# A change to a kernel

A Trainium2 kernel in raw Bass. Each change is traced through the code before it is run; then its result is given, and at the end why.

## The inputs

From the reference program:

~~~python
D_MODEL = 1024
BATCH = 1
SEQ = 512
DEPTH = 1
DEC_BATCH = 1
DEC_SEQ = 32
PAST_LEN = 512
CHUNK = 64
MIX_WIDTH = D_MODEL
WIDTH_A = MIX_WIDTH // 2
WIDTH_B = MIX_WIDTH - WIDTH_A
IN_COLS = 3 * WIDTH_A + 2 * WIDTH_B
CONV_A = 3
CONV_B = 31
N_KEYS = 128
N_EXPERTS = N_KEYS * N_KEYS
PEER_HEADS = 8
PEER_TOPK = 16
D_KEY = 128
PEER_BLOCK = 128
EPS = 1e-6
kernel_name = 'hymba_style_conv_hybrid_peer_stream_step'
_drawn_inputs = setup_inputs
def setup_inputs(seed: int = 0) -> dict:
    key = jax.random.key(seed)
    ks = jax.random.split(key, 20)
    f32 = jnp.float32
    def nrm(k, shape, scale):
        return jax.random.normal(k, shape, f32) * scale
    def gain(k, shape):
        return 1.0 + 0.05 * jax.random.normal(k, shape, f32)
    return {
        'x_prompt': nrm(ks[0], (BATCH, SEQ, D_MODEL), 1.0),
        'x_sample': nrm(ks[1], (DEC_BATCH, DEC_SEQ, D_MODEL), 1.0),
        'cache_conv_a': nrm(ks[2], (DEPTH, DEC_BATCH, CONV_A - 1, WIDTH_A), 1.0),
        'cache_conv_b': nrm(ks[3], (DEPTH, DEC_BATCH, CONV_B - 1, WIDTH_B), 1.0),
        'norm_mix_g': gain(ks[4], (DEPTH, D_MODEL)),
        'w_in': nrm(ks[5], (DEPTH, D_MODEL, IN_COLS), D_MODEL ** -0.5),
        'conv_a_w': nrm(ks[6], (DEPTH, CONV_A, WIDTH_A), CONV_A ** -0.5),
        'conv_b_w': nrm(ks[7], (DEPTH, CONV_B, WIDTH_B), CONV_B ** -0.5),
        'conv_b_b': nrm(ks[8], (DEPTH, WIDTH_B), 0.02),
        'conv_norm_g': gain(ks[9], (DEPTH, WIDTH_B)),
        'conv_norm_b': nrm(ks[10], (DEPTH, WIDTH_B), 0.02),
        'out_norm_a_g': gain(ks[11], (DEPTH, WIDTH_A)),
        'out_norm_b_g': gain(ks[12], (DEPTH, WIDTH_B)),
        'w_out': nrm(ks[13], (DEPTH, MIX_WIDTH, D_MODEL), MIX_WIDTH ** -0.5),
        'norm_ffn_g': gain(ks[14], (DEPTH, D_MODEL)),
        'w_q': nrm(ks[15], (DEPTH, D_MODEL, PEER_HEADS * 2 * D_KEY), D_MODEL ** -0.5),
        'sub_keys': nrm(ks[16], (DEPTH, PEER_HEADS, 2, N_KEYS, D_KEY), D_KEY ** -0.5),
        'u_experts': nrm(ks[17], (DEPTH, N_EXPERTS, D_MODEL), D_MODEL ** -0.5),
        'v_experts': nrm(ks[18], (DEPTH, N_EXPERTS, D_MODEL), PEER_HEADS ** -0.5),
        'final_norm_g': gain(ks[19], (D_MODEL,)),
    }
def setup_inputs(seed=0):
    import zlib
    import numpy as np
    out = dict(_drawn_inputs(seed))
    spreads = {}
    factors = {'conv_norm_b': 3.316}
    for name, (base, spread) in spreads.items():
        noise = np.random.default_rng([zlib.crc32(name.encode()), seed]).standard_normal(out[name].shape)
        drawn = base * np.exp(spread * noise) if base else spread * noise
        out[name] = __import__('jax').numpy.asarray(drawn.astype(out[name].dtype))
    for name, factor in factors.items():
        out[name] = (out[name] * factor).astype(out[name].dtype)
    return out
~~~

## The kernel

This version passes the check below. Parts that the changes do not touch are left out, as marked.

~~~python
from contextlib import ExitStack
import concourse.bass as bass
from concourse import mybir
F32 = mybir.dt.float32
F32R = mybir.dt.float32r
U32 = mybir.dt.uint32
I32 = mybir.dt.int32
F16 = mybir.dt.float16
ALU = mybir.AluOpType
ACT = mybir.ActivationFunctionType
AX_X = mybir.AxisListType.X
P = 128
D = 1024
KC = D // P
T_PROMPT, T_SAMPLE = 512, 32
T = T_PROMPT + T_SAMPLE
HALF = T // 2
WIDTH = 512
WC = WIDTH // P
TAPS_A, TAPS_B = 3, 31
HIST_A, HIST_B = TAPS_A - 1, TAPS_B - 1
PAD_A = 2 * HIST_A + T
PAD_B = 2 * HIST_B + T
HEADS, TOPK, NKEYS = 8, 16, 128
TILES = (T + P - 1) // P
EPS = 1e-6
RING = 4
N_IN, N_OUT, N_Q = 5 * WC, KC, 2 * HEADS
N_U = NKEYS
GROUP = 8
GROUPS = NKEYS // GROUP
N_V = GROUPS * KC
FIRST_OUT = N_IN
FIRST_Q = FIRST_OUT + N_OUT
FIRST_U = FIRST_Q + N_Q
FIRST_V = FIRST_U + N_U
N_UNITS = FIRST_V + N_V
GATE_UP = 2.0 ** 14
GT = 32
GTS = T // GT
BATCH = 4
BATCHES = GT // BATCH
U_BEFORE = 10
U_AFTER = N_U // RING - U_BEFORE - GTS
PARAMS = {}
N_PARAMS = 0
# ... lines 47 to 51 left out
CACHE_A = WC * 2 * HIST_A
N_CACHE = CACHE_A + WC * 2 * HIST_B
def build(nc, stream, x_t, params, sub_keys, y_t, caches):
    gates_dram = nc.dram_tensor("gates_dram", (GTS, P, NKEYS, GT), F32, kind="Internal").ap()
    acts_dram = nc.dram_tensor("acts_dram", (N_U, P, T), F32, kind="Internal").ap()
    with ExitStack() as ctx:
        def sb_in(stack, name, shape, dt=F32):
            return stack.enter_context(nc.sbuf_tensor(name, shape, dt))
        def sb(name, shape, dt=F32):
            return sb_in(ctx, name, shape, dt)
        def sem(name):
            return ctx.enter_context(nc.semaphore(name))
        par = sb("par", [P, N_PARAMS])
        hid = sb("hid", [P, KC, T])
        mov_hi = sb("mov_hi", [P, KC, T], F32R)
        mov_lo = sb("mov_lo", [P, KC, T], F32R)
        raw = sb("raw", [P, RING, KC * P])
        w_hi = sb("w_hi", [P, RING, KC * P], F32R)
        w_lo = sb("w_lo", [P, RING, KC * P], F32R)
# ... lines 71 to 75 left out
        std = sb("std", [P, T])
        rstd = sb("rstd", [P, T])
        cache_out = sb("cache_out", [P, N_CACHE])
        mixer = ExitStack()
        proj = sb_in(mixer, "proj", [P, N_IN, T])
# ... lines 81 to 83 left out
        nrm = sb_in(mixer, "nrm", [P, KC, T])
        sq = sb_in(mixer, "sq", [P, KC, T])
# ... lines 86 to 125 left out
        final = ExitStack()
        sq_f = sb_in(final, "sq_f", [P, KC, T])
        y_sb = sb_in(final, "y_sb", [P, KC, T])
        final.close()
        ps_unit = ctx.enter_context(nc.psum_tensor("ps_unit", [P, 4, 512], F32))
        ps_misc = ctx.enter_context(nc.psum_tensor("ps_misc", [P, 4, 512], F32))
        params_in = sem("params_in")
        x_in = sem("x_in")
        keys_in = sem("keys_in")
        raw_in = [sem(f"raw_in{s}") for s in range(RING)]
        hi_made = sem("hi_made")
        lo_made = sem("lo_made")
        unit_done = sem("unit_done")
        act_took = sem("act_took")
        dve_took = sem("dve_took")
        consts_made = sem("consts_made")
        iota_made = sem("iota_made")
        ident_made = sem("ident_made")
        sq_made = sem("sq_made")
        sum_done = sem("sum_done")
        std_made = sem("std_made")
        nrm_made = sem("nrm_made")
        mov_hi_made = sem("mov_hi_made")
        mov_lo_made = sem("mov_lo_made")
        conv_b_made = sem("conv_b_made")
        ya_made = sem("ya_made")
        centred = sem("centred")
        scaled_b = sem("scaled_b")
        silu_made = sem("silu_made")
# ... lines 155 to 175 left out
        def par_col(name, i, n=1):
            return par[:, PARAMS[name] + i:PARAMS[name] + i + n]
        def halves(ap):
            return ap.rearrange("p (a b) -> p a b", a=2)
        def unit_psum(j):
            return ps_unit[:, 2 * (j % 2):2 * (j % 2) + 2, 0:HALF]
        def sum_psum(pair_of_banks):
            return ps_misc[:, 2 * pair_of_banks:2 * pair_of_banks + 2, 0:HALF]
        @block.sync
        def _(sp):
            def load(lap, j):
                if not (isinstance(lap, int) and lap == 0):
                    sp.wait_ge(hi_made, RING * (lap - 1) + j + 1)
                    sp.wait_ge(lo_made, RING * (lap - 1) + j + 1)
                src = stream[bass.ds(RING * lap + j, 1)].rearrange("a p n -> p (a n)")
                sp.dma_start(raw[:, j, :], src).then_inc(raw_in[j], 16)
            def load_acts(half, q):
                for n in (2 * q, 2 * q + 1):
                    sp.wait_ge(act_saved[n], 16 * (half + 1))
                acts = acts_dram[bass.ds(4 * half + 2 * q, 2)].rearrange("e p t -> p e t")
                sp.dma_start(acts_in[:, q], acts).then_inc(acts_back[q], 16)
            def load_gates(pair_lap, s):
                g = gates_dram[:, :, bass.ds(4 * (2 * pair_lap + s), 4), :].rearrange("g p e t -> p g (e t)")
                sp.dma_start(gates_in[:, s].rearrange("p g e t -> p g (e t)"), g).then_inc(gates_back[s], 16)
            sp.dma_start(hid[:], x_t).then_inc(x_in, 16)
            sp.dma_start(par[:], params).then_inc(params_in, 16)
            for j in range(RING):
                load(0, j)
            with sp.Fori(1, FIRST_V // RING - 4) as lap:
                for j in range(RING):
                    load(lap, j)
            sp.wait_ge(g_saved[0], 16 * ((GTS + 1) // 2))
            sp.wait_ge(g_saved[1], 16 * (GTS // 2))
            for s in range(2):
                load_gates(0, s)
                load_acts(0, s)
            with sp.Fori(FIRST_V // RING - 4, FIRST_V // RING) as lap:
                for j in range(RING):
                    load(lap, j)
            sp.wait_ge(prod_made, 2)
            load_acts(1, 0)
            def value_lap(pair_lap, s, gates_too=True):
                v = 8 * pair_lap + 4 * s
                sp.wait_ge(prod_made, v + 4)
                if gates_too:
                    load_gates(pair_lap + 1, s)
                load_acts(2 * pair_lap + s + 1, 1)
                for j in range(RING):
                    if j == 2 and gates_too:
                        sp.wait_ge(prod_made, v + 6)
                        load_acts(2 * pair_lap + s + 2, 0)
                    load(2 * pair_lap + s + FIRST_V // RING, j)
            with sp.Fori(0, GROUPS - 1) as pair_lap:
                value_lap(pair_lap, 0)
                value_lap(pair_lap, 1)
            value_lap(GROUPS - 1, 0, gates_too=False)
            for j in range(RING):
                load(N_UNITS // RING - 1, j)
            sp.wait_ge(y_saved, 16 * KC)
            sp.wait_ge(cache_saved, 16)
        @block.gpsimd
        def _(pool):
            nc.gpsimd.memset(ones[:], 1.0).then_inc(consts_made, 1)
            nc.gpsimd.memset(eps[:], EPS).then_inc(consts_made, 1)
            nc.gpsimd.iota(iota_i[:], [[1, P]], base=0, channel_multiplier=0).then_inc(iota_made, 1)
            nc.gpsimd.memset(ident[:], 0.0).then_inc(ident_made, 1)
            pool.wait_ge(ident_made, 1)
            nc.gpsimd.affine_select(out=ident[:], in_=ident[:], compare_op=ALU.not_equal, fill=1.0, base=0,
                                    pattern=[[-1, P]], channel_multiplier=1).then_inc(ident_made, 1)
            def split_low(lap, j):
                pool.wait_ge(raw_in[j], 16 * (lap + 1))
                pool.wait_ge(hi_made, RING * lap + j + 1)
                if not (isinstance(lap, int) and lap == 0):
                    pool.wait_ge(unit_done, RING * (lap - 1) + j + 1)
                nc.gpsimd.tensor_tensor(w_lo[:, j, :], raw[:, j, :], w_hi[:, j, :].bitcast(F32),
                                        ALU.subtract).then_inc(lo_made, 1)
            for j in range(RING):
                split_low(0, j)
            with pool.Fori(1, N_UNITS // RING) as lap:
                for j in range(RING):
                    split_low(lap, j)
        @block.tensor
        def _(pe):
            def unit(lap, j, hi, lo):
                u = RING * lap + j
                pe.wait_ge(hi_made, u + 1)
                pe.wait_ge(lo_made, u + 1)
                out = unit_psum(j)
                for k in range(KC):
                    for n, (w, m) in enumerate(((w_hi, hi), (w_hi, lo), (w_lo, hi))):
                        for a in range(2):
                            last = nc.tensor.matmul(out[:, a, :], w[:, j, k * P:(k + 1) * P],
                                                    m[:, k, a * HALF:(a + 1) * HALF],
                                                    start=(k == 0 and n == 0), stop=(k == KC - 1 and n == 2))
                last.then_inc(unit_done, 1)
            def channel_sum(src, chunks, to):
                for k in range(chunks):
                    for a in range(2):
                        last = nc.tensor.matmul(sum_psum(to)[:, a, :], ones[:], src(k)[:, a * HALF:(a + 1) * HALF],
                                                start=(k == 0), stop=(k == chunks - 1))
                last.then_inc(sum_done, 1)
            pe.wait_ge(consts_made, 2)
            pe.wait_ge(sq_made, KC)
            channel_sum(lambda k: sq[:, k], KC, 0)
            pe.wait_ge(mov_hi_made, KC)
            pe.wait_ge(mov_lo_made, KC)
            for j in range(RING):
                if j >= 2:
                    pe.wait_ge(act_took, j - 1)
                unit(0, j, mov_hi, mov_lo)
            with pe.Fori(1, N_IN // RING) as lap:
                for j in range(RING):
                    pe.wait_ge(act_took, RING * lap + j - 1)
                    unit(lap, j, mov_hi, mov_lo)
            pe.wait_ge(conv_b_made, WC)
            channel_sum(lambda c: proj[:, 2 * c], WC, 0)
            pe.wait_ge(sq_made, KC + WC)
            channel_sum(lambda c: sq[:, WC + c], WC, 1)
            pe.wait_ge(std_made, 2)
            pe.wait_ge(sq_made, KC + 2 * WC)
            channel_sum(lambda c: sq[:, c], WC, 1)
            pe.wait_ge(sq_made, KC + 3 * WC)
            channel_sum(lambda c: sq[:, c], WC, 0)
            pe.wait_ge(mov_hi_made, 2 * KC)
            pe.wait_ge(mov_lo_made, 2 * KC)
            pe.wait_ge(act_took, N_IN)
            for n in range(N_OUT):
                if n >= 2:
                    pe.wait_ge(dve_took, n - 1)
                unit(FIRST_OUT // RING + n // RING, n % RING, mov_hi, mov_lo)
            pe.wait_ge(sq_made, 2 * KC + 3 * WC)
            channel_sum(lambda k: sq[:, k], KC, 0)
            pe.wait_ge(mov_hi_made, 3 * KC)
            pe.wait_ge(mov_lo_made, 3 * KC)
            pe.wait_ge(dve_took, N_OUT)
            pe.wait_ge(keys_in, 16)
            def head_scores(head, s):
                pe.wait_ge(act_took, N_IN + 2 * head + 2)
                if not (isinstance(head, int) and head == 0):
                    pe.wait_ge(scores_took, head)
                for t in range(TILES):
                    n = min(P, T - t * P)
                    for side in range(2):
                        last = nc.tensor.matmul(ps_misc[0:n, t // 2, (t % 2) * 256 + side * P:(t % 2) * 256 + side * P + P],
                                                q_ring[:, 2 * s + side, t * P:t * P + n],
                                                key_view(head, s, side), start=True, stop=True)
                last.then_inc(scores_done, 1)
            def key_view(head, s, side):
                return keys[:, bass.ds(2 * head + side, 1), :].rearrange("p a n -> p (a n)")
# ... lines 325 to 338 left out
            def u_unit(lap, j):
                pe.wait_ge(act_took, N_IN + N_Q + RING * lap + j - 1)
                unit(FIRST_U // RING + lap, j, mov_hi, mov_lo)
# ... lines 342 to 360 left out
            def gate_batch(tg, b):
                n = BATCHES * tg + b
                pe.wait_ge(hot_made, n + 1)
                if not (isinstance(tg, int) and tg == 0 and b < 4):
                    pe.wait_ge(g_took, n - 3)
                for x in range(BATCH):
                    for m, g in enumerate((gated_hi, gated_lo)):
                        last = nc.tensor.matmul(ps_misc[:, b % 4, x * P:(x + 1) * P], hot_j[:, b % 2, x],
                                                g[:, b % 2, x], start=(m == 0), stop=(m == 1))
                last.then_inc(g_done, 1)
            def gate_group(tg):
                for j in range(RING):
                    gate_batch(tg, 2 * j)
                    gate_batch(tg, 2 * j + 1)
                    u_unit(tg + U_BEFORE, j)
# ... lines 376 to 378 left out
            with pe.Fori(N_U // RING - U_AFTER, N_U // RING) as lap:
                for j in range(RING):
                    u_unit(lap, j)
            def value_group(pair_lap, s):
                g = 2 * pair_lap + s
                pe.wait_ge(prod_made, GROUP * (g + 1))
                for n in range(KC):
                    first = isinstance(pair_lap, int) and pair_lap == 0 and s == 0 and n < 2
                    if not first:
                        pe.wait_ge(dve_took, N_OUT + KC * g + n - 1)
                    unit(FIRST_V // RING + 2 * g + n // RING, n % RING, prod_hi[:, s], prod_lo[:, s])
            pe.wait_ge(act_took, N_IN + N_Q + N_U)
            value_group(0, 0)
            value_group(0, 1)
            with pe.Fori(1, GROUPS // 2) as pair_lap:
                value_group(pair_lap, 0)
                value_group(pair_lap, 1)
            pe.wait_ge(sq_made, 3 * KC + 3 * WC)
            channel_sum(lambda k: sq_f[:, k], KC, 0)
        @block.scalar
        def _(act):
            def split_high(lap, j):
                lap, j = lap + j // RING, j % RING
                act.wait_ge(raw_in[j], 16 * (lap + 1))
                if not (isinstance(lap, int) and lap == 0):
                    act.wait_ge(unit_done, RING * (lap - 1) + j + 1)
                nc.scalar.activation(w_hi[:, j, :], raw[:, j, :], ACT.Copy).then_inc(hi_made, 1)
            def take(lap, j, out, func=ACT.Copy):
                act.wait_ge(unit_done, RING * lap + j + 1)
                nc.scalar.activation(halves(out), unit_psum(j), func).then_inc(act_took, 1)
            def root(n, to, scale):
                act.wait_ge(sum_done, n)
                nc.scalar.activation(halves(std[:]), sum_psum(to), ACT.Sqrt, bias=eps[:], scale=scale).then_inc(std_made, 1)
            def mov_high(n0, chunks):
                for n, k in enumerate(chunks):
                    act.wait_ge(nrm_made, n0 + n + 1)
                    nc.scalar.activation(mov_hi[:, k], nrm[:, k], ACT.Copy).then_inc(mov_hi_made, 1)
            act.wait_ge(x_in, 16)
            act.wait_ge(consts_made, 2)
            for k in range(KC):
                nc.scalar.activation(sq[:, k], hid[:, k], ACT.Square).then_inc(sq_made, 1)
            split_high(0, 0)
            split_high(0, 1)
            root(1, 0, 1.0 / D)
            mov_high(0, range(KC))
            def mix_unit(lap, j, func):
                split_high(lap, j + 2)
                out = proj[:, bass.ds(RING * lap + j, 1)].rearrange("p a t -> p (a t)")
                take(lap, j, out, func)
# ... lines 428 to 430 left out
            with act.Fori(2 * WC // RING, N_IN // RING) as lap:
                for j in range(RING):
                    mix_unit(lap, j, ACT.Copy)
            for c in range(WC):
                act.wait_ge(ya_made, c + 1)
                nc.scalar.activation(sq[:, WC + c], proj[:, 2 * WC + 3 * c], ACT.Square).then_inc(sq_made, 1)
            root(3, 1, 1.0 / WIDTH)
            mov_high(KC, range(WC))
            act.wait_ge(cache_made, 1)
            act.dma_start(caches, cache_out[:]).then_inc(cache_saved, 16)
            for c in range(WC):
                act.wait_ge(centred, c + 1)
                nc.scalar.activation(sq[:, c], proj[:, 2 * c], ACT.Square).then_inc(sq_made, 1)
            root(4, 1, 1.0 / WIDTH)
            for c in range(WC):
                act.wait_ge(scaled_b, c + 1)
                nc.scalar.activation(proj[:, 2 * c + 1], proj[:, 2 * c], ACT.Silu, bias=par_col("conv_norm_b", c),
                                     scale=par_col("conv_norm_g", c)).then_inc(silu_made, 1)
            for c in range(WC):
                act.wait_ge(silu_made, c + 1)
                nc.scalar.activation(sq[:, c], proj[:, 2 * c + 1], ACT.Square).then_inc(sq_made, 1)
            root(5, 0, 1.0 / WIDTH)
            mov_high(KC + WC, range(WC, KC))
            for n in range(N_OUT):
                split_high(FIRST_OUT // RING, n + 2)
                act.wait_ge(dve_took, n + 1)
                nc.scalar.activation(sq[:, n], hid[:, n], ACT.Square).then_inc(sq_made, 1)
            root(6, 0, 1.0 / D)
            mov_high(2 * KC, range(KC))
            def take_scores(head):
                act.wait_ge(scores_done, head + 1)
                for b in range(2):
                    nc.scalar.activation(
                        scores[:, bass.ds(head, 1), 2 * b:2 * b + 2, :].rearrange("p a t n -> p (a t n)"),
                        ps_misc[:, b, :], ACT.Copy)
                nc.scalar.activation(
                    scores[0:T_SAMPLE, bass.ds(head, 1), TILES - 1, :].rearrange("p a n -> p (a n)"),
                    ps_misc[0:T_SAMPLE, 2, 0:2 * NKEYS], ACT.Copy).then_inc(scores_took, 1)
            def q_unit(lap, j):
                split_high(FIRST_Q // RING + lap, j + 2)
                take(FIRST_Q // RING + lap, j, q_ring[:, j])
# ... lines 472 to 484 left out
            def spill(lap, j):
                act.wait_ge(act_took, N_IN + N_Q + RING * lap + j + 1)
                dst = acts_dram[bass.ds(RING * lap + j, 1)].rearrange("a p t -> p (a t)")
                act.dma_start(dst, act_ring[:, j % 2]).then_inc(act_saved[j], 16)
            def u_unit(lap, j, first=False, between=None):
                split_high(FIRST_U // RING + lap, j + 2)
                if not first:
                    act.wait_ge(act_saved[(j + 2) % RING], 16 * (lap + j // 2))
                if between:
                    between()
                take(FIRST_U // RING + lap, j, act_ring[:, j % 2], ACT.Gelu)
                spill(lap, j)
# ... lines 497 to 511 left out
            def take_gates(tg, s, b):
                act.wait_ge(g_done, BATCHES * tg + b + 1)
                nc.scalar.activation(gates[:, s, :, BATCH * b:BATCH * (b + 1)].rearrange("p i t -> p t i"),
                                     ps_misc[:, b % 4, :].rearrange("p (t i) -> p t i", t=BATCH),
                                     ACT.Copy, scale=1.0 / GATE_UP).then_inc(g_took, 1)
            def gate_group(tg, s, first):
                for j in range(RING):
                    def between():
                        if j == 0 and not first:
                            act.wait_ge(g_saved[s], 8 * (tg - s))
                        take_gates(tg, s, 2 * j)
                        take_gates(tg, s, 2 * j + 1)
                    u_unit(U_BEFORE + tg, j, between=between)
                act.wait_ge(g_took, BATCHES * (tg + 1))
                dst = gates_dram[bass.ds(tg, 1)].rearrange("a p i t -> p (a i t)")
                act.dma_start(dst, gates[:, s].rearrange("p i t -> p (i t)")).then_inc(g_saved[s], 16)
# ... lines 528 to 536 left out
            with act.Fori(FIRST_V // RING, N_UNITS // RING - 1) as lap:
                for j in range(RING):
                    split_high(lap, j + 2)
            for j in range(2):
                split_high(N_UNITS // RING - 1, j + 2)
            for n in range(KC):
                act.wait_ge(dve_took, N_OUT + N_V - KC + n + 1)
                nc.scalar.activation(sq_f[:, n], hid[:, n], ACT.Square).then_inc(sq_made, 1)
            root(7, 0, 1.0 / D)
            for k in range(KC):
# ... lines 547 to 549 left out
        def _(dve):
            count = {"n": 0, "loop": 0}
            def step(ins):
                ins.then_inc(dve_step, 1)
                count["n"] += 1
            def settle():
                dve.wait_ge(dve_step, count["n"] + count["loop"])
            def settle_for_max():
                settle()
                dve.sem_inc(dve_step, 1)
                count["n"] += 1
            def norm_chunks(n_std, src, gains, chunks):
                dve.wait_ge(std_made, n_std)
                step(nc.vector.reciprocal(rstd[:], std[:]))
                settle()
                for k in chunks:
                    nc.vector.scalar_tensor_tensor(out=nrm[:, k], in0=src(k), scalar=gains(k), in1=rstd[:],
                                                   op0=ALU.mult, op1=ALU.mult).then_inc(nrm_made, 1)
            def mov_low(n0, chunks):
                for n, k in enumerate(chunks):
                    dve.wait_ge(mov_hi_made, n0 + n + 1)
                    dve.wait_ge(nrm_made, n0 + n + 1)
                    nc.vector.tensor_tensor(mov_lo[:, k], nrm[:, k], mov_hi[:, k].bitcast(F32),
                                            ALU.subtract).then_inc(mov_lo_made, 1)
            dve.wait_ge(params_in, 16)
            nc.vector.memset(pad_a[:, :, 0:HIST_A], 0.0)
            nc.vector.memset(pad_b[:, :, 0:HIST_B], 0.0)
            nc.vector.tensor_copy(pad_a[:, :, HIST_A + T_PROMPT:2 * HIST_A + T_PROMPT],
                                  par_col("hist_a", 0, WC * HIST_A).rearrange("p (c n) -> p c n", c=WC))
            step(nc.vector.tensor_copy(pad_b[:, :, HIST_B + T_PROMPT:2 * HIST_B + T_PROMPT],
                                       par_col("hist_b", 0, WC * HIST_B).rearrange("p (c n) -> p c n", c=WC)))
            dve.wait_ge(x_in, 16)
            norm_chunks(1, lambda k: hid[:, k], lambda k: par_col("mix_g", k), range(KC))
            mov_low(0, range(KC))
            def causal_conv(pad, hist, taps, weight, bias, out, c):
                n = hist + T
                acc = conv[:, 0:n]
                if bias is None:
                    step(nc.vector.tensor_scalar(acc, pad[:, c, 0:n], weight(0), None, ALU.mult))
                else:
                    step(nc.vector.tensor_scalar(acc, pad[:, c, 0:n], weight(0), bias, ALU.mult, ALU.add))
                settle()
                for k in range(1, taps - 1):
                    step(nc.vector.scalar_tensor_tensor(out=acc, in0=pad[:, c, k:k + n], scalar=weight(k), in1=acc,
                                                        op0=ALU.mult, op1=ALU.add))
                    settle()
                for at, to, m in ((0, 0, T_PROMPT), (T_PROMPT + hist, T_PROMPT, T_SAMPLE)):
                    last = nc.vector.scalar_tensor_tensor(
                        out=out[:, to:to + m], in0=pad[:, c, at + taps - 1:at + taps - 1 + m],
                        scalar=weight(taps - 1), in1=conv[:, at:at + m], op0=ALU.mult, op1=ALU.add)
                return last
# ... lines 601 to 609 left out
            for c in range(WC):
# ... lines 611 to 616 left out
                step(causal_conv(pad_a, HIST_A, TAPS_A, lambda k: par_col("conv_a_w", c * TAPS_A + k), None, h, c))
                settle()
                nc.vector.tensor_tensor(h, h, b, ALU.mult).then_inc(ya_made, 1)
            for pad, hist, at in ((pad_a, HIST_A, 0), (pad_b, HIST_B, CACHE_A)):
                out = cache_out[:, at:at + WC * 2 * hist].rearrange("p (c s n) -> p c s n", c=WC, s=2)
                nc.vector.tensor_copy(out[:, :, 0, :], pad[:, :, T_PROMPT:T_PROMPT + hist])
                last = nc.vector.tensor_copy(out[:, :, 1, :], pad[:, :, 2 * hist + T - hist:2 * hist + T])
            last.then_inc(cache_made, 1)
            dve.wait_ge(sum_done, 2)
            mean = conv[:, 0:T]
            step(nc.vector.tensor_scalar(halves(mean), sum_psum(0), 1.0 / WIDTH, None, ALU.mult))
            settle()
            for c in range(WC):
                nc.vector.tensor_tensor(proj[:, 2 * c], proj[:, 2 * c], mean, ALU.subtract).then_inc(centred, 1)
            norm_chunks(2, lambda c: proj[:, 2 * WC + 3 * c], lambda c: par_col("out_a_g", c), range(WC))
            mov_low(KC, range(WC))
            dve.wait_ge(std_made, 3)
            step(nc.vector.reciprocal(rstd[:], std[:]))
            settle()
            dve.wait_ge(centred, WC)
            for c in range(WC):
                nc.vector.tensor_tensor(proj[:, 2 * c], proj[:, 2 * c], rstd[:], ALU.mult).then_inc(scaled_b, 1)
            dve.wait_ge(silu_made, WC)
            norm_chunks(4, lambda k: proj[:, 2 * (k - WC) + 1], lambda k: par_col("out_b_g", k - WC), range(WC, KC))
            mov_low(KC + WC, range(WC, KC))
            for n in range(N_OUT):
                dve.wait_ge(unit_done, FIRST_OUT + n + 1)
                nc.vector.tensor_tensor(halves(hid[:, n]), halves(hid[:, n]), unit_psum(n), ALU.add).then_inc(dve_took, 1)
            dve.wait_ge(dve_took, N_OUT)
            norm_chunks(5, lambda k: hid[:, k], lambda k: par_col("ffn_g", k), range(KC))
            mov_low(2 * KC, range(KC))
            dve.wait_ge(iota_made, 1)
            dve.wait_ge(mov_lo_made, 3 * KC)
            step(nc.vector.tensor_copy(iota[:], iota_i[:]))
            settle()
# ... lines 652 to 654 left out
            LOWEST = -3.0e38
            with dve.Fori(0, HEADS) as head:
                PER_HEAD = 27
# ... lines 658 to 796 left out
            def collect(pair_lap, s, n):
                g = 2 * pair_lap + s
                dve.wait_ge(unit_done, FIRST_V + KC * g + n + 1)
                nc.vector.tensor_tensor(halves(hid[:, n]), halves(hid[:, n]), unit_psum(n), ALU.add).then_inc(dve_took, 1)
# ... lines 801 to 810 left out
            for n in range(KC):
                collect(GROUPS // 2 - 1, 1, n)
            count["n"] += 2 * N_U
            dve.wait_ge(dve_took, N_OUT + N_V)
            dve.wait_ge(std_made, 6)
            step(nc.vector.reciprocal(rstd[:], std[:]))
            settle()
            for k in range(KC):
                nc.vector.scalar_tensor_tensor(out=y_sb[:, k], in0=hid[:, k], scalar=par_col("final_g", k), in1=rstd[:],
                                               op0=ALU.mult, op1=ALU.mult).then_inc(y_made, 1)
def kernel(x_prompt, x_sample, cache_conv_a, cache_conv_b, norm_mix_g, w_in, conv_a_w, conv_b_w, conv_b_b,
           conv_norm_g, conv_norm_b, out_norm_a_g, out_norm_b_g, w_out, norm_ffn_g, w_q, sub_keys, u_experts,
# ... lines 823 to 826 left out
    def columns(w):
        w = np.asarray(w).reshape(KC, P, -1, P)
        return w.transpose(2, 1, 0, 3).reshape(-1, P, KC * P)
    def per_channel(a, chunks):
        a = np.asarray(a).reshape(chunks, P, -1)
        return a.transpose(1, 0, 2).reshape(P, -1)
    w_in_units = columns(w_in[0])
    order = [n * WC + c for c in range(WC) for n in (3, 4)] + [n * WC + c for c in range(WC) for n in (0, 1, 2)]
    u = np.asarray(u_experts[0]).reshape(NKEYS, P, KC, P).transpose(0, 3, 2, 1).reshape(N_U, P, KC * P)
    v = np.asarray(v_experts[0]).reshape(GROUPS, GROUP, P, KC, P).transpose(0, 3, 2, 1, 4).reshape(N_V, P, GROUP * P)
    stream = np.concatenate([w_in_units[order], columns(w_out[0]), columns(w_q[0]), u, v])
    x = np.concatenate([np.asarray(x_prompt[0]), np.asarray(x_sample[0])])
    x_t = np.ascontiguousarray(x.reshape(T, KC, P).transpose(2, 1, 0))
    params = np.concatenate([
# ... lines 841 to 844 left out
        per_channel(np.asarray(cache_conv_a[0, 0]).T, WC), per_channel(np.asarray(cache_conv_b[0, 0]).T, WC)], axis=1)
# ... lines 846 to 848 left out
    ins = [nc.dram_tensor(name, a.shape, mybir.dt.from_np(a.dtype), kind="ExternalInput").ap()
           for name, a in arrays.items()]
    y_t = nc.dram_tensor("y_t", (P, KC, T), F32, kind="ExternalOutput").ap()
    caches = nc.dram_tensor("caches", (P, N_CACHE), F32, kind="ExternalOutput").ap()
# ... lines 853 to 855 left out
    def cache(at, hist, which):
        c = got["caches"][:, at:at + WC * 2 * hist].reshape(P, WC, 2, hist)[:, :, which]
        return np.ascontiguousarray(c.transpose(2, 1, 0).reshape(1, 1, hist, WIDTH))
# ... lines 859 to 861 left out
~~~

## The check

Each version is built for the chip and then run in the instruction-level simulator with its race detector on. The run must end, and the outputs must be finite and agree with the reference within bounds. A version can fail by a data race, a semaphore race, a deadlock, NaN or inf, wrong values, a read of memory that it has not written, or a refusal by the build. The simulator fills memory that was never written with NaN and refuses most reads of bytes that still belong to an earlier tile. The race detector takes semaphore waits and drains, with what follows from them, as order. Queue order serves between TensorE's matmuls and transposes, except in the row-tile case below; on another engine it does not order a compute instruction's write after an earlier compute instruction's read, whatever the distance. It also counts as data races, when nothing orders them, two engines on one PSUM bank and 32-partition quadrant, reads included; two matmuls from different row tiles of one tiling mode into one bank and quadrant; and two Pool instructions in which different Q7 cores both read or both write the same 16 partitions, the cores being counted from each operand's start partition. A wait on an engine's compute instruction covers its earlier compute instructions. Most reads of SBUF or PSUM bytes last written under another tensor's name are refused, padding included.

## Change 1, to the kernel above

~~~diff
--- before.py
+++ after.py
@@ -24,12 +24,14 @@
 HEADS, TOPK, NKEYS = 8, 16, 128
 TILES = (T + P - 1) // P
 EPS = 1e-6
+XQ = 4
 RING = 4
 N_IN, N_OUT, N_Q = 5 * WC, KC, 2 * HEADS
 N_U = NKEYS
 GROUP = 8
 GROUPS = NKEYS // GROUP
 N_V = GROUPS * KC
+OUTPUTS = 2 * KC
 FIRST_OUT = N_IN
 FIRST_Q = FIRST_OUT + N_OUT
 FIRST_U = FIRST_Q + N_Q
@@ -40,7 +42,7 @@
 GTS = T // GT
 BATCH = 4
 BATCHES = GT // BATCH
-U_BEFORE = 10
+U_BEFORE = 11
 U_AFTER = N_U // RING - U_BEFORE - GTS
 PARAMS = {}
 N_PARAMS = 0
@@ -130,7 +132,7 @@
         ps_unit = ctx.enter_context(nc.psum_tensor("ps_unit", [P, 4, 512], F32))
         ps_misc = ctx.enter_context(nc.psum_tensor("ps_misc", [P, 4, 512], F32))
         params_in = sem("params_in")
-        x_in = sem("x_in")
+        x_in = [sem(f"x_in{q}") for q in range(XQ)]
         keys_in = sem("keys_in")
         raw_in = [sem(f"raw_in{s}") for s in range(RING)]
         hi_made = sem("hi_made")
@@ -142,8 +144,11 @@
         iota_made = sem("iota_made")
         ident_made = sem("ident_made")
         sq_made = sem("sq_made")
+        out_half_done = sem("out_half_done")
+        hid_made = sem("hid_made")
         sum_done = sem("sum_done")
         std_made = sem("std_made")
+        rstd_made = sem("rstd_made")
         nrm_made = sem("nrm_made")
         mov_hi_made = sem("mov_hi_made")
         mov_lo_made = sem("mov_lo_made")
@@ -197,8 +202,11 @@
             def load_gates(pair_lap, s):
                 g = gates_dram[:, :, bass.ds(4 * (2 * pair_lap + s), 4), :].rearrange("g p e t -> p g (e t)")
                 sp.dma_start(gates_in[:, s].rearrange("p g e t -> p g (e t)"), g).then_inc(gates_back[s], 16)
-            sp.dma_start(hid[:], x_t).then_inc(x_in, 16)
-            sp.dma_start(par[:], params).then_inc(params_in, 16)
+            for q in range(XQ):
+                part = slice(q * KC // XQ, (q + 1) * KC // XQ)
+                sp.dma_start(hid[:, part], x_t[:, part]).then_inc(x_in[q], 16)
+                if q == 0:
+                    sp.dma_start(par[:], params).then_inc(params_in, 16)
             for j in range(RING):
                 load(0, j)
             with sp.Fori(1, FIRST_V // RING - 4) as lap:
@@ -268,15 +276,17 @@
                                                     m[:, k, a * HALF:(a + 1) * HALF],
                                                     start=(k == 0 and n == 0), stop=(k == KC - 1 and n == 2))
                 last.then_inc(unit_done, 1)
-            def channel_sum(src, chunks, to):
-                for k in range(chunks):
+            def channel_sum(src, ks, chunks, to, n_sq=None):
+                for k in ks:
+                    if n_sq is not None:
+                        pe.wait_ge(sq_made, n_sq + k + 1)
                     for a in range(2):
                         last = nc.tensor.matmul(sum_psum(to)[:, a, :], ones[:], src(k)[:, a * HALF:(a + 1) * HALF],
                                                 start=(k == 0), stop=(k == chunks - 1))
-                last.then_inc(sum_done, 1)
+                    if k == chunks - 1:
+                        last.then_inc(sum_done, 1)
             pe.wait_ge(consts_made, 2)
-            pe.wait_ge(sq_made, KC)
-            channel_sum(lambda k: sq[:, k], KC, 0)
+            channel_sum(lambda k: sq[:, k], range(KC), KC, 0, 0)
             pe.wait_ge(mov_hi_made, KC)
             pe.wait_ge(mov_lo_made, KC)
             for j in range(RING):
@@ -287,27 +297,48 @@
                 for j in range(RING):
                     pe.wait_ge(act_took, RING * lap + j - 1)
                     unit(lap, j, mov_hi, mov_lo)
+            def out_unit(group, n):
+                j = n % RING
+                u = FIRST_OUT + group * WC + n
+                pe.wait_ge(hi_made, u + 1)
+                pe.wait_ge(lo_made, u + 1)
+                for o in range(2):
+                    q = KC * group + 2 * n + o
+                    if q >= 2:
+                        pe.wait_ge(dve_took, q - 1)
+                    out = unit_psum(o)
+                    for k in range(WC):
+                        for m, (w, mov) in enumerate(((w_hi, mov_hi), (w_hi, mov_lo), (w_lo, mov_hi))):
+                            for a in range(2):
+                                at = (WC * o + k) * P
+                                last = nc.tensor.matmul(out[:, a, :], w[:, j, at:at + P],
+                                                        mov[:, WC * group + k, a * HALF:(a + 1) * HALF],
+                                                        start=(k == 0 and m == 0), stop=(k == WC - 1 and m == 2))
+                    last.then_inc(unit_done if o else out_half_done, 1)
             pe.wait_ge(conv_b_made, WC)
-            channel_sum(lambda c: proj[:, 2 * c], WC, 0)
-            pe.wait_ge(sq_made, KC + WC)
-            channel_sum(lambda c: sq[:, WC + c], WC, 1)
+            channel_sum(lambda c: proj[:, 2 * c], range(WC), WC, 0)
+            channel_sum(lambda c: sq[:, WC + c], range(WC), WC, 1, KC)
+            pe.wait_ge(mov_hi_made, KC + WC)
+            pe.wait_ge(mov_lo_made, KC + WC)
+            pe.wait_ge(act_took, N_IN)
+            out_unit(0, 0)
+            out_unit(0, 1)
+            pe.wait_ge(centred, WC)
+            channel_sum(lambda c: sq[:, c], range(WC), WC, 0, KC + WC)
+            out_unit(0, 2)
+            out_unit(0, 3)
             pe.wait_ge(std_made, 2)
-            pe.wait_ge(sq_made, KC + 2 * WC)
-            channel_sum(lambda c: sq[:, c], WC, 1)
-            pe.wait_ge(sq_made, KC + 3 * WC)
-            channel_sum(lambda c: sq[:, c], WC, 0)
+            channel_sum(lambda c: sq[:, c], range(WC), WC, 1, KC + 2 * WC)
             pe.wait_ge(mov_hi_made, 2 * KC)
             pe.wait_ge(mov_lo_made, 2 * KC)
-            pe.wait_ge(act_took, N_IN)
-            for n in range(N_OUT):
-                if n >= 2:
-                    pe.wait_ge(dve_took, n - 1)
-                unit(FIRST_OUT // RING + n // RING, n % RING, mov_hi, mov_lo)
-            pe.wait_ge(sq_made, 2 * KC + 3 * WC)
-            channel_sum(lambda k: sq[:, k], KC, 0)
+            for n in range(WC):
+                out_unit(1, n)
+                if n > 0:
+                    channel_sum(lambda k: sq[:, k], range(2 * n - 2, 2 * n), KC, 0, KC + 3 * WC)
+            channel_sum(lambda k: sq[:, k], range(KC - 2, KC), KC, 0, KC + 3 * WC)
             pe.wait_ge(mov_hi_made, 3 * KC)
             pe.wait_ge(mov_lo_made, 3 * KC)
-            pe.wait_ge(dve_took, N_OUT)
+            pe.wait_ge(dve_took, OUTPUTS)
             pe.wait_ge(keys_in, 16)
             def head_scores(head, s):
                 pe.wait_ge(act_took, N_IN + 2 * head + 2)
@@ -379,22 +410,25 @@
             with pe.Fori(N_U // RING - U_AFTER, N_U // RING) as lap:
                 for j in range(RING):
                     u_unit(lap, j)
-            def value_group(pair_lap, s):
+            def value_group(pair_lap, s, final=False):
                 g = 2 * pair_lap + s
                 pe.wait_ge(prod_made, GROUP * (g + 1))
                 for n in range(KC):
                     first = isinstance(pair_lap, int) and pair_lap == 0 and s == 0 and n < 2
                     if not first:
-                        pe.wait_ge(dve_took, N_OUT + KC * g + n - 1)
+                        pe.wait_ge(dve_took, OUTPUTS + KC * g + n - 1)
                     unit(FIRST_V // RING + 2 * g + n // RING, n % RING, prod_hi[:, s], prod_lo[:, s])
+                    if final and n >= 2:
+                        channel_sum(lambda k: sq_f[:, k], (n - 2,), KC, 0, 2 * KC + 3 * WC)
             pe.wait_ge(act_took, N_IN + N_Q + N_U)
             value_group(0, 0)
             value_group(0, 1)
-            with pe.Fori(1, GROUPS // 2) as pair_lap:
+            with pe.Fori(1, GROUPS // 2 - 1) as pair_lap:
                 value_group(pair_lap, 0)
                 value_group(pair_lap, 1)
-            pe.wait_ge(sq_made, 3 * KC + 3 * WC)
-            channel_sum(lambda k: sq_f[:, k], KC, 0)
+            value_group(GROUPS // 2 - 1, 0)
+            value_group(GROUPS // 2 - 1, 1, final=True)
+            channel_sum(lambda k: sq_f[:, k], range(KC - 2, KC), KC, 0, 2 * KC + 3 * WC)
         @block.scalar
         def _(act):
             def split_high(lap, j):
@@ -413,9 +447,9 @@
                 for n, k in enumerate(chunks):
                     act.wait_ge(nrm_made, n0 + n + 1)
                     nc.scalar.activation(mov_hi[:, k], nrm[:, k], ACT.Copy).then_inc(mov_hi_made, 1)
-            act.wait_ge(x_in, 16)
             act.wait_ge(consts_made, 2)
             for k in range(KC):
+                act.wait_ge(x_in[k * XQ // KC], 16)
                 nc.scalar.activation(sq[:, k], hid[:, k], ACT.Square).then_inc(sq_made, 1)
             split_high(0, 0)
             split_high(0, 1)
@@ -431,17 +465,23 @@
             with act.Fori(2 * WC // RING, N_IN // RING) as lap:
                 for j in range(RING):
                     mix_unit(lap, j, ACT.Copy)
+            first_out = FIRST_OUT // RING
+            split_high(first_out, 2)
+            split_high(first_out, 3)
             for c in range(WC):
                 act.wait_ge(ya_made, c + 1)
                 nc.scalar.activation(sq[:, WC + c], proj[:, 2 * WC + 3 * c], ACT.Square).then_inc(sq_made, 1)
+            mov_high(KC, range(WC))
             root(3, 1, 1.0 / WIDTH)
-            mov_high(KC, range(WC))
             act.wait_ge(cache_made, 1)
             act.dma_start(caches, cache_out[:]).then_inc(cache_saved, 16)
             for c in range(WC):
                 act.wait_ge(centred, c + 1)
                 nc.scalar.activation(sq[:, c], proj[:, 2 * c], ACT.Square).then_inc(sq_made, 1)
-            root(4, 1, 1.0 / WIDTH)
+            split_high(first_out + 1, 0)
+            split_high(first_out + 1, 1)
+            act.wait_ge(rstd_made, 2)
+            root(4, 0, 1.0 / WIDTH)
             for c in range(WC):
                 act.wait_ge(scaled_b, c + 1)
                 nc.scalar.activation(proj[:, 2 * c + 1], proj[:, 2 * c], ACT.Silu, bias=par_col("conv_norm_b", c),
@@ -449,11 +489,14 @@
             for c in range(WC):
                 act.wait_ge(silu_made, c + 1)
                 nc.scalar.activation(sq[:, c], proj[:, 2 * c + 1], ACT.Square).then_inc(sq_made, 1)
-            root(5, 0, 1.0 / WIDTH)
             mov_high(KC + WC, range(WC, KC))
-            for n in range(N_OUT):
-                split_high(FIRST_OUT // RING, n + 2)
-                act.wait_ge(dve_took, n + 1)
+            root(5, 1, 1.0 / WIDTH)
+            split_high(first_out + 1, 2)
+            split_high(first_out + 1, 3)
+            for n in range(KC):
+                if n in (2, 4):
+                    split_high(FIRST_Q // RING, n // 2 - 1)
+                act.wait_ge(hid_made, n + 1)
                 nc.scalar.activation(sq[:, n], hid[:, n], ACT.Square).then_inc(sq_made, 1)
             root(6, 0, 1.0 / D)
             mov_high(2 * KC, range(KC))
@@ -540,7 +583,7 @@
             for j in range(2):
                 split_high(N_UNITS // RING - 1, j + 2)
             for n in range(KC):
-                act.wait_ge(dve_took, N_OUT + N_V - KC + n + 1)
+                act.wait_ge(dve_took, OUTPUTS + N_V - KC + n + 1)
                 nc.scalar.activation(sq_f[:, n], hid[:, n], ACT.Square).then_inc(sq_made, 1)
             root(7, 0, 1.0 / D)
             for k in range(KC):
@@ -560,8 +603,8 @@
                 count["n"] += 1
             def norm_chunks(n_std, src, gains, chunks):
                 dve.wait_ge(std_made, n_std)
-                step(nc.vector.reciprocal(rstd[:], std[:]))
-                settle()
+                nc.vector.reciprocal(rstd[:], std[:]).then_inc(rstd_made, 1)
+                dve.wait_ge(rstd_made, n_std)
                 for k in chunks:
                     nc.vector.scalar_tensor_tensor(out=nrm[:, k], in0=src(k), scalar=gains(k), in1=rstd[:],
                                                    op0=ALU.mult, op1=ALU.mult).then_inc(nrm_made, 1)
@@ -578,7 +621,8 @@
                                   par_col("hist_a", 0, WC * HIST_A).rearrange("p (c n) -> p c n", c=WC))
             step(nc.vector.tensor_copy(pad_b[:, :, HIST_B + T_PROMPT:2 * HIST_B + T_PROMPT],
                                        par_col("hist_b", 0, WC * HIST_B).rearrange("p (c n) -> p c n", c=WC)))
-            dve.wait_ge(x_in, 16)
+            for q in range(XQ):
+                dve.wait_ge(x_in[q], 16)
             norm_chunks(1, lambda k: hid[:, k], lambda k: par_col("mix_g", k), range(KC))
             mov_low(0, range(KC))
             def causal_conv(pad, hist, taps, weight, bias, out, c):
@@ -617,32 +661,60 @@
                 step(causal_conv(pad_a, HIST_A, TAPS_A, lambda k: par_col("conv_a_w", c * TAPS_A + k), None, h, c))
                 settle()
                 nc.vector.tensor_tensor(h, h, b, ALU.mult).then_inc(ya_made, 1)
+                dve.wait_ge(ya_made, c + 1)
+                nc.vector.tensor_scalar(nrm[:, c], h, par_col("out_a_g", c), None, ALU.mult).then_inc(nrm_made, 1)
             for pad, hist, at in ((pad_a, HIST_A, 0), (pad_b, HIST_B, CACHE_A)):
                 out = cache_out[:, at:at + WC * 2 * hist].rearrange("p (c s n) -> p c s n", c=WC, s=2)
                 nc.vector.tensor_copy(out[:, :, 0, :], pad[:, :, T_PROMPT:T_PROMPT + hist])
                 last = nc.vector.tensor_copy(out[:, :, 1, :], pad[:, :, 2 * hist + T - hist:2 * hist + T])
             last.then_inc(cache_made, 1)
+            mov_low(KC, range(WC))
             dve.wait_ge(sum_done, 2)
             mean = conv[:, 0:T]
             step(nc.vector.tensor_scalar(halves(mean), sum_psum(0), 1.0 / WIDTH, None, ALU.mult))
             settle()
             for c in range(WC):
                 nc.vector.tensor_tensor(proj[:, 2 * c], proj[:, 2 * c], mean, ALU.subtract).then_inc(centred, 1)
-            norm_chunks(2, lambda c: proj[:, 2 * WC + 3 * c], lambda c: par_col("out_a_g", c), range(WC))
-            mov_low(KC, range(WC))
+            rstd_a, rstd_b, part = proj[:, 2 * WC + 1], proj[:, 2 * WC + 2], (proj[:, 2 * WC + 4], proj[:, 2 * WC + 5])
+            def add_output(q, factor):
+                n = FIRST_OUT + q // 2
+                if q % 2:
+                    dve.wait_ge(unit_done, n + 1)
+                else:
+                    dve.wait_ge(out_half_done, q // 2 + 1)
+                k = q % KC
+                nc.vector.tensor_tensor(halves(part[q % 2]), unit_psum(q), halves(factor), ALU.mult).then_inc(dve_took, 1)
+                dve.wait_ge(dve_took, q + 1)
+                ins = nc.vector.tensor_tensor(hid[:, k], hid[:, k], part[q % 2], ALU.add)
+                if q < KC:
+                    step(ins)
+                else:
+                    ins.then_inc(hid_made, 1)
+            dve.wait_ge(std_made, 2)
+            nc.vector.reciprocal(rstd_a, std[:]).then_inc(rstd_made, 1)
+            dve.wait_ge(rstd_made, 2)
+            for q in range(WC):
+                add_output(q, rstd_a)
             dve.wait_ge(std_made, 3)
-            step(nc.vector.reciprocal(rstd[:], std[:]))
-            settle()
+            nc.vector.reciprocal(rstd[:], std[:]).then_inc(rstd_made, 1)
+            dve.wait_ge(rstd_made, 3)
             dve.wait_ge(centred, WC)
             for c in range(WC):
                 nc.vector.tensor_tensor(proj[:, 2 * c], proj[:, 2 * c], rstd[:], ALU.mult).then_inc(scaled_b, 1)
-            dve.wait_ge(silu_made, WC)
-            norm_chunks(4, lambda k: proj[:, 2 * (k - WC) + 1], lambda k: par_col("out_b_g", k - WC), range(WC, KC))
+            for q in range(WC, KC):
+                add_output(q, rstd_a)
+            for c in range(WC):
+                dve.wait_ge(silu_made, c + 1)
+                nc.vector.tensor_scalar(nrm[:, WC + c], proj[:, 2 * c + 1], par_col("out_b_g", c), None,
+                                        ALU.mult).then_inc(nrm_made, 1)
             mov_low(KC + WC, range(WC, KC))
-            for n in range(N_OUT):
-                dve.wait_ge(unit_done, FIRST_OUT + n + 1)
-                nc.vector.tensor_tensor(halves(hid[:, n]), halves(hid[:, n]), unit_psum(n), ALU.add).then_inc(dve_took, 1)
-            dve.wait_ge(dve_took, N_OUT)
+            dve.wait_ge(std_made, 4)
+            nc.vector.reciprocal(rstd_b, std[:]).then_inc(rstd_made, 1)
+            dve.wait_ge(rstd_made, 4)
+            settle()
+            for q in range(KC, OUTPUTS):
+                add_output(q, rstd_b)
+            dve.wait_ge(hid_made, KC)
             norm_chunks(5, lambda k: hid[:, k], lambda k: par_col("ffn_g", k), range(KC))
             mov_low(2 * KC, range(KC))
             dve.wait_ge(iota_made, 1)
@@ -811,10 +883,10 @@
             for n in range(KC):
                 collect(GROUPS // 2 - 1, 1, n)
             count["n"] += 2 * N_U
-            dve.wait_ge(dve_took, N_OUT + N_V)
+            dve.wait_ge(dve_took, OUTPUTS + N_V)
             dve.wait_ge(std_made, 6)
-            step(nc.vector.reciprocal(rstd[:], std[:]))
-            settle()
+            nc.vector.reciprocal(rstd[:], std[:]).then_inc(rstd_made, 1)
+            dve.wait_ge(rstd_made, 6)
             for k in range(KC):
                 nc.vector.scalar_tensor_tensor(out=y_sb[:, k], in0=hid[:, k], scalar=par_col("final_g", k), in1=rstd[:],
                                                op0=ALU.mult, op1=ALU.mult).then_inc(y_made, 1)
@@ -834,7 +906,9 @@
     order = [n * WC + c for c in range(WC) for n in (3, 4)] + [n * WC + c for c in range(WC) for n in (0, 1, 2)]
     u = np.asarray(u_experts[0]).reshape(NKEYS, P, KC, P).transpose(0, 3, 2, 1).reshape(N_U, P, KC * P)
     v = np.asarray(v_experts[0]).reshape(GROUPS, GROUP, P, KC, P).transpose(0, 3, 2, 1, 4).reshape(N_V, P, GROUP * P)
-    stream = np.concatenate([w_in_units[order], columns(w_out[0]), columns(w_q[0]), u, v])
+    w_out_units = np.asarray(w_out[0]).reshape(2, WC, P, KC // 2, 2, P).transpose(0, 3, 2, 4, 1, 5)
+    w_out_units = w_out_units.reshape(N_OUT, P, KC * P)
+    stream = np.concatenate([w_in_units[order], w_out_units, columns(w_q[0]), u, v])
     x = np.concatenate([np.asarray(x_prompt[0]), np.asarray(x_sample[0])])
     x_t = np.ascontiguousarray(x.reshape(T, KC, P).transpose(2, 1, 0))
     params = np.concatenate([
~~~

### Trace

1. Diff, in order.
 - Constants: XQ=4, OUTPUTS=16, U_BEFORE 10 to 11 (U_AFTER becomes 32-11-17=4).
 - Semaphores: x_in becomes four; out_half_done, hid_made and rstd_made are new.
 - SP: x is loaded in four parts of two chunks, with params after the first.
 - PE: channel_sum takes a chunk list and per-chunk sq_made waits. out_unit yields two half-K outputs per weight unit in ps_unit. The order of sums on ps_misc pairs 0 and 1 changes, and the last value group is peeled with sums of sq_f inside it.
 - Act: splits for units 22 to 29 move, mov_high/root pairs swap, root(4) reads pair 0 and root(5) pair 1, and the hid squares wait on hid_made.
 - DVE: nrm receives gain-only products. rstd_a, rstd_b and two part buffers live in proj[:, 9], 10, 12 and 13. add_output replaces the hid additions.
 - Host: w_out is re-laid.

2. x_in. Part q covers chunks 2q and 2q+1. Act waits `x_in[k * XQ // KC]`: k=0 gives 0, k=3 gives 1, k=7 gives 3. DVE waits for all four. Each part has its own semaphore, each reaching 16, so no completion can stand in for another.

3. Host layout. reshape(2, 4, 128, 4, 2, 128) followed by (0,3,2,4,1,5) gives group, n, row, o, k, column. The kernel reads column `(WC * o + k) * P` of unit group*4+n and multiplies by mov chunk 4*group+k. The output chunk is 2n+o, and DVE uses k = q % 8 with q = 8*group+2n+o. These agree, and N_OUT stays 8 units.

4. Do ps_unit banks collide? q=0 follows `act_took >= N_IN`. q=2 reuses banks 0,1 and waits dve_took 1; q=15 waits 14. DVE's multiply q waits out_half_done q//2+1 or unit_done 20+q//2+1, before PE touches that pair again. The PSUM input is one operand and the factor lies in SBUF, which is legal on VectorE.

5. Is ps_misc ordered? Sum 2 goes to pair 0, sum 3 to pair 1. Sum 4 goes to pair 0 after centred 4, which follows the mean's read. Sum 5 goes to pair 1 after std_made 2 (root 3's read). Sum 6 goes to pair 0; its first matmul needs sq_made 21, which Act issues after root(4) and root(5). Its start flag occurs only at k=0 in each bank, and the interleaved out_units use ps_unit, so has_written bits survive.

6. std and rstd counts. std_made runs 1 to 6 for roots 1,3,4,5,6,7. rstd_made runs 1 (first norm), 2 (rstd_a), 3 (rstd), 4 (rstd_b), 5 (ffn) and 6 (final). root(4) overwrites std only after rstd_made 2; root(5) follows scaled_b waits, and root(6) follows hid_made waits, each covering the preceding reciprocal. The removed settle() calls are replaced by rstd_made waits, which cover earlier DVE work such as the pad copies.

7. part buffers. Multiply q writes part[q%2], last read by add q-2. Between them DVE waits dve_took q for multiply q-1, issued after add q-2, so the write is ordered. hid chunk k at q=8+k follows settle(), which covers the steps for q below 8. The cc factors in proj 9 and 12 were last read before ya_made, waited up to 4. The b factors in 10 and 13 are last read by the multiply that itself increments ya_made in the same loop.

8. nrm and mov. `nrm[:, c]` is rewritten after mov_hi_made 8 was waited and after ya_made c+1, a DVE instruction later than mov_low(0)'s reads. mov_hi 0..3 is rewritten after Act took unit 19, so PE has finished reading it; mov_lo waits on mov_hi_made. Closed by those waits.

9. Split order at the output projection. Mix lap 4 makes units 20 and 21; then 22, 23 (waiting unit_done 19, 20); 24, 25 (21, 22); 26, 27 (23, 24); 28 and 29 at n=2 and n=4 (25, 26). q_unit continues with 30. Can PE block them? out_unit(0,0) and (0,1) run before the sum of centred squares, giving 21 and 22. For 24, out_unit(0,3) needs dve_took up to 6, available from the adds q=4,5 after scaled_b. For 26, out_unit(1,1) precedes the sum that needs sq chunk 0. No cycle here.

10. The same question for the peeled final value group. FIRST_V=20+8+16+128=172 and N_UNITS=300, so there are 75 laps. The last group g=15 has units 292 to 299: n=0..3 are lap 73 and n=4..7 are lap 74.
 PE: after unit n=2 (index 294) unit_done is 295. Then `if final and n >= 2` calls channel_sum with k=0, which waits `sq_made, n_sq + k + 1` = 2*8+3*4+0+1 = 29.
 Who raises sq_made to 29? Earlier squares total 8+4+4+4+8=28. The next is Act's `nc.scalar.activation(sq_f[:, n], ...)` at n=0.

11. What stands before that on Act? The loop over laps 43 to 73 calls split_high(lap, j+2), ending with (74, 1). Then
 `for j in range(2): split_high(N_UNITS // RING - 1, j + 2)`
 makes (74, 2) and (74, 3). split_high waits `unit_done, RING * (lap - 1) + j + 1`: for (74,2) that is 4*73+3=295, met; for (74,3) it is 4*73+4=296. Only PE's unit index 295, which is n=3, gives 296. PE issues it after the channel_sum of k=0.
 So Act waits for unit n=3 before it can square chunk 0, and PE waits for the square of chunk 0 before unit n=3.

12. Can something else release it? DVE can collect n=0, raising dve_took to 16+120+1, but Act has not reached that wait. The Act wait sits in its own program order ahead of the squares, and no other engine increments unit_done in the printed code. The previous form put all sums after all units, so the cycle is new. An overtaking square is impossible, since the sequencer blocks at the semaphore wait. The cycle holds on every schedule.

13. Remaining places. U_BEFORE=11 shifts u laps consistently through u_unit on PE and Act in the printed lines; the hidden head-loop parts and the left-out DVE lines around collect cannot be checked. `dve_took` thresholds with OUTPUTS match 16 output takes where printed.

14. Weighing. Steps 2 to 9 close, and the hidden parts give no firm fault. Steps 10 to 12 give a certain circular wait in the last value group: PE at sq_made 29, Act at unit_done 296. Numbers never come out, as y is never written. The forecast is a deadlock.

Verdict before the run: it deadlocks (chance of passing: 3 in 100).

### Result

The version deadlocked.

~~~text
DeadlockException: Deadlock detected!
simulate(): machine quiescent with 5 timeline(s) still parked — deadlock:
  Core 0: ACT waits for SP, SP waits for ACT.
  The program has branches, so an instruction said to be still to come may never run.
  Core 0: ACT is stuck at I-6787 (EventSemaphore, just before kernel.py:439): raw_in0 (Sem106) is 624 and must be >= 640. SP I-145 (DMACopy, kernel.py:196) would add 16, but comes 12 instructions after I-117, where SP is stuck; 4 more instructions would add to it.
  Core 0: SP is stuck at I-117 (EventSemaphore, just before kernel.py:204): g_saved0 (Sem144) is 128 and must be >= 144. ACT I-6811 (DMACopy, kernel.py:570) would add 16, but comes 14 instructions after I-6787, where ACT is stuck.
  Core 0: PE is stuck at I-8563 (FusedRegOps, just before kernel.py:275): act_took (Sem113) is 146 and must be >= 147. ACT I-6795 (Activation, kernel.py:442) would add 1, but comes 5 instructions after I-6787, where ACT is stuck; 5 more instructions would add to it.
  Core 0: DVE is stuck at I-8005 (EventSemaphore, just before kernel.py:861): gates_back0 (Sem152) is 0 and must be >= 16. SP I-118 (DMACopy, kernel.py:204) would add 16, but comes 1 instruction after I-117, where SP is stuck; 1 more instruction would add to it.
  Core 0: PL is stuck at I-8546 (FusedRegOps, just before kernel.py:258): raw_in0 (Sem106) is 624 and must be >= 640. SP I-145 (DMACopy, kernel.py:196) would add 16, but comes 12 instructions after I-117, where SP is stuck; 4 more instructions would add to it.
~~~

## Trying a fix

ACT needs raw_in0 at 640, the load of lap 39; SP, at 624 after laps 0 to 38, waits for g_saved0 at 144, the ninth even gate group. `U_BEFORE = 11` puts group 16 on U lap 27, stream lap 38, whose j=2 calls split_high(38, 4), the split of (39, 0), before saving gates. At 10 it needed only lap 38. PE, Pool and DVE starve behind this. SP must load one lap more before its gate waits: both bounds should follow U_AFTER, which keeps the longer lead. Steps 10 to 12 found a second cycle, still ahead: ACT's split (74, 3) waits for unit_done 296 before square 0, which PE awaits before unit 295. Moving that split behind square 0 keeps PE's early sums.

~~~diff
--- before.py
+++ after.py
@@ -210,5 +210,5 @@
             for j in range(RING):
                 load(0, j)
-            with sp.Fori(1, FIRST_V // RING - 4) as lap:
+            with sp.Fori(1, FIRST_V // RING - U_AFTER + 1) as lap:
                 for j in range(RING):
                     load(lap, j)
@@ -218,5 +218,5 @@
                 load_gates(0, s)
                 load_acts(0, s)
-            with sp.Fori(FIRST_V // RING - 4, FIRST_V // RING) as lap:
+            with sp.Fori(FIRST_V // RING - U_AFTER + 1, FIRST_V // RING) as lap:
                 for j in range(RING):
                     load(lap, j)
@@ -581,9 +581,10 @@
                 for j in range(RING):
                     split_high(lap, j + 2)
-            for j in range(2):
-                split_high(N_UNITS // RING - 1, j + 2)
+            split_high(N_UNITS // RING - 1, 2)
             for n in range(KC):
                 act.wait_ge(dve_took, OUTPUTS + N_V - KC + n + 1)
                 nc.scalar.activation(sq_f[:, n], hid[:, n], ACT.Square).then_inc(sq_made, 1)
+                if n == 0:
+                    split_high(N_UNITS // RING - 1, 3)
             root(7, 0, 1.0 / D)
             for k in range(KC):
~~~

With U_AFTER 4 the first SP loop ends at lap 39 and the second covers 40 to 42, so group 16 finds its weights. At the end, square 0 needs only the collect of n=0; PE then runs unit 295, which frees split (74, 3) before sum 1 needs square 1. Counts are unchanged. The risks are the left-out memory layout around sq_f, written slightly earlier, and a race or wrong value that the deadlock hid; success seems likely. Chance of passing: 84 in 100.

The patched version passed the check.

The pass bears out that the patched version has neither cycle, but no run tested hunks 1 and 2 without hunk 3; it was not run on a chip. The patch cures the fault: U_BEFORE 11 and the early sums stay. The split (74, 3) gives up its place ahead of the first square. "square 0 needs only the collect of n=0" is too strong: `split_high(N_UNITS // RING - 1, 2)` and its waits still come first.

## Why change 1 failed

A wait must not stand, in its engine's order, before the work that its increment needs. The old literal 4 met this by value: with U_AFTER 5, SP's boundary 43 - 4 equals 43 - 5 + 1. The rule is the code's semaphore arithmetic, and a chip would hang too, since the Trainium skill's page on debugging hangs lists unsatisfiable semaphore waits as a cause.

The trace in hindsight. The outcome was right, the cause given for it was not: the run stops in the last gate group, long before the value groups.
Step 13 stops short: "U_BEFORE=11 shifts u laps consistently" holds for the printed lines of PE and Act that it names, but SP's constant 4 did not follow.
Step 14 is false on what the run meets: "PE at sq_made 29, Act at unit_done 296". The message shows PE at act_took and Act at raw_in0.
The cycle of steps 10 to 12 recounts correctly from the code as a second fault; no run reached it, and the patched version lacks it.

To carry over. When a change moves a phase boundary such as `U_BEFORE`, recount on every engine the literal lap bounds tied to it, and compare the last lap loaded before a wait with the furthest look-ahead split that must precede its increment.
